# A change to a kernel

A Trainium2 kernel in Tile. Each change is traced through the code before it is run; then its result is given, and at the end why.

## The inputs

From the reference program:

~~~python
D_MODEL = 1024
BATCH = 1
SEQ = 256
DEPTH = 1
D_MIX = D_MODEL
HEAD_DIM = 64
D_ATTN = D_MIX // 2
D_CONV = D_MIX - D_ATTN
N_HEADS = D_ATTN // HEAD_DIM
N_KV = 2
HPG = N_HEADS // N_KV
KV_DIM = N_KV * HEAD_DIM
N_MIX_GROUPS = D_MIX // HEAD_DIM
CONV_WIDTH = 3
CMP_LEN = 32
CMP_STRIDE = 16
CMP_HIDDEN = 256
SLC_LEN = 64
N_SELECT = 16
WINDOW = 512
Q_BLOCK = 128
N_BUCKETS = 32
MAX_DISTANCE = 128
N_GROUPS = 8
EXPERTS_PER_GROUP = 8
N_EXPERTS = N_GROUPS * EXPERTS_PER_GROUP
TOP_K = 2
D_EXPERT = D_MODEL // 2
MOE_BLOCK = 128
FORCED_SCORE = 1e4
EPS = 1e-6
N_IN = D_ATTN + 6 * KV_DIM + 3 * N_HEADS + 3 * D_CONV
DEPTH_2 = 2
GRID_W = 64
CTX_LEN = 256
FOURIER_HEADS = 4
FOURIER_HEAD_DIM = D_MODEL // 8
FOURIER_WIDTH = FOURIER_HEADS * FOURIER_HEAD_DIM
N_Q_HEADS = (D_MODEL // 2) // HEAD_DIM
N_KV_HEADS = 2
GQA_GROUP = N_Q_HEADS // N_KV_HEADS
ATTN_WIDTH = N_Q_HEADS * HEAD_DIM
KV_WIDTH = N_KV_HEADS * HEAD_DIM
Q_END = FOURIER_WIDTH + ATTN_WIDTH
WINDOW_2 = 128
def setup_inputs(seed=0):
    out = dict(first_inputs(seed))
    for name, value in second_inputs(seed + 1).items():
        if name != "x":
            out[name + "_2"] = value
    return out
def setup_inputs(seed=0):
    import zlib
    import numpy as np
    out = dict(_drawn_inputs(seed))
    spreads = {}
    factors = {'b_ada': 3.81,
     'norm1_w': 5.698,
     'q_norm_w': 8.0,
     'k_norm_w': 8.0,
     'cmp_pos_k': 8.0,
     'cmp_pos_v': 3.447,
     'out_norm_w': 7.807,
     'norm2_w': 8.0,
     'b_group': 8.0,
     'b_expert': 8.0,
     'ctx_2': 3.863,
     'norm_mix_g_2': 10.471,
     'norm_ffn_g_2': 9.528,
     'attn_sink_2': 8.0,
     'ada_b_2': 2.675,
     'pool_scale_2': 5.573}
    for name, (base, spread) in spreads.items():
        noise = np.random.default_rng([zlib.crc32(name.encode()), seed]).standard_normal(out[name].shape)
        drawn = base * np.exp(spread * noise) if base else spread * noise
        out[name] = jnp.asarray(drawn.astype(out[name].dtype))
    for name, factor in factors.items():
        out[name] = (out[name] * factor).astype(out[name].dtype)
    return out
~~~

## The kernel

This version passes the check below. Parts that the changes do not touch are left out, as marked.

~~~python
import math
from contextlib import ExitStack
import numpy as np
import concourse.bass as bass
import concourse.tile as tile
from concourse import mybir
F32 = mybir.dt.float32
F32R = mybir.dt.float32r
I32 = mybir.dt.int32
AF = mybir.ActivationFunctionType
ALU = mybir.AluOpType
AX = mybir.AxisListType
P = 128
D = 1024
KT = 8
S = 256
H = 8
E = 64
FE = 512
FF = 2816
EPS = 1e-6
NEG = -1e30
NCMP = 15
SLOT = 32
PSUM = {"g": 3, "n": 1, "s": 2, "t": 1, "o": 1}
NQUAD = E // 4
ALL, LOW, HIGH = slice(0, P), slice(0, 64), slice(64, P)
FC = 256
NC = FF // FC
def _cols(a):
    a = np.asarray(a)
    return a.reshape(-1, P).T
class _Pack:
    def __init__(self):
        self.parts, self.at, self.n = [], {}, 0
    def add(self, name, a):
        a = np.asarray(a, np.float32)
        a = a.reshape(P, -1)
        self.at[name] = (self.n, a.shape[1])
        self.parts.append(a)
        self.n += a.shape[1]
    def array(self):
        return np.ascontiguousarray(np.concatenate(self.parts, axis=1))
def _mix_perm():
    p = []
    for i in range(4):
        p += list(range(64 * i, 64 * i + 64)) + list(range(256 + 64 * i, 256 + 64 * i + 64))
    return np.array(p + list(range(512, 1024)))
def _win_cols():
    q = _mix_perm()[:512]
    kv = [512 + 128 * j + np.arange(128) for j in range(6)]
    b, c, u = [1304 + 512 * j + np.arange(512) for j in range(3)]
    tiles = [kv[0], kv[1], q[0:128], q[128:256], q[256:384], q[384:512], kv[2], kv[4]]
    for t in range(4):
        s = slice(128 * t, 128 * t + 128)
        tiles += [u[s], c[s], b[s]]
    return np.concatenate(tiles)
def _val_cols():
    kv = [512 + 128 * j + np.arange(128) for j in (3, 5)]
    b, i, g = np.meshgrid(np.arange(3), np.arange(4), np.arange(2), indexing="ij")
    return np.concatenate(kv + [1280 + 3 * (4 * g + i).reshape(-1) + b.reshape(-1)])
def _t5_onehot():
    m = np.arange(512)
    delta = m - 255
    n = np.maximum(delta, 0)
    nf = np.maximum(n, 1).astype(np.float32)
    large = 16 + (np.log(nf / np.float32(16.0)) / np.float32(math.log(8.0)) * np.float32(16.0)).astype(np.int32)
    bucket = np.where(n < 16, n, np.minimum(large, 31))
    oh = np.zeros((P, 512), np.float32)
    ok = delta >= 0
    oh[bucket[ok], m[ok]] = 1.0
    oh[32, ~ok] = 1.0
    return oh
def _rope():
    pos = np.arange(S)
    inv = (10000.0 ** (-np.arange(16, dtype=np.float64) / 16)).astype(np.float32)
    row, col = (pos // 64).astype(np.float32), (pos % 64).astype(np.float32)
    ang = np.concatenate([row[:, None] * inv[None], col[:, None] * inv[None]], axis=-1)
    a = np.repeat(ang.T, 2, axis=0)
    a = np.concatenate([a, a], axis=0)
    swap = np.zeros((P, P), np.float32)
    i = np.arange(0, P, 2)
    swap[i + 1, i] = -1.0
    swap[i, i + 1] = 1.0
    return np.cos(a).astype(np.float32), np.sin(a).astype(np.float32), swap
def _dft():
    k = np.arange(128)
    a = 2 * np.pi * ((k[:, None] * k[None]) % 128) / 128
    n = np.arange(S)
    b = 2 * np.pi * ((n[:, None] * n[None]) % S) / S
    sc = 1.0 / math.sqrt(S * 128)
    c256 = (np.cos(b) * sc).reshape(2, P, S).transpose(1, 0, 2)
    s256 = (-np.sin(b) * sc).reshape(2, P, S).transpose(1, 0, 2)
    return np.concatenate([np.cos(a), np.sin(a)], 1), c256, s256
def _pool_mats():
    t = np.arange(S)
    m = []
    for w in (2, 4, 8, 16):
        lo, hi = np.clip(t - w // 2, 0, S), np.clip(t + w // 2, 0, S)
        inside = (t[:, None] >= lo[None]) & (t[:, None] < hi[None])
        m.append(inside / (hi - lo)[None] - np.eye(S))
    return np.stack(m).reshape(4, 2, P, S).transpose(2, 0, 1, 3).astype(np.float32)
# ... lines 103 to 132 left out
def _vectors(x):
# ... lines 134 to 136 left out
    v.add("qn", np.tile(x["q_norm_w"][0], 2)[:, None])
    v.add("kn", np.tile(x["k_norm_w"][0], (1, 2)).T)
# ... lines 139 to 156 left out
def _pack_inputs(x):
# ... lines 158 to 170 left out
    ins["cw1"] = np.stack([x["cmp_v_w1"][0], x["cmp_k_w1"][0]])
    for n in ("w1", "w3", "w2"):
        ins[n] = x[n][0]
    ins["ada_w_2"] = x["ada_w_2"]
    tiles = np.concatenate([np.arange(1024, 1280), 512 + _mix_perm()[:512], np.arange(512)])
# ... lines 176 to 186 left out
class _Net:
    def __init__(self, ctx, tc, a, at, dbg=None):
        self.ctx, self.tc, self.nc, self.a, self.dbg = ctx, tc, tc.nc, a, dbg
        self.cat, self.lat, self.vat = at
        pool = lambda n, b=1, **k: ctx.enter_context(tc.tile_pool(name=n, bufs=b, **k))
        self.keep = pool("keep")
        self.ring = pool("ring", 6)
        self.work = pool("work", 2)
        self.psp = pool("psp", 1, space=bass.MemoryType.PSUM)
        self.dram = pool("dram", 1, space=bass.MemoryType.DRAM)
        self.seq = 0
        self.stack = None
    def dump(self, name, ap):
        if self.dbg is not None and name in self.dbg:
            self.nc.gpsimd.dma_start(self.dbg[name], ap)
    def nm(self, s):
        self.seq += 1
        return f"{s}{self.seq}"
    def ps(self, tag="g"):
        return self.psp.tile([P, 512], F32, tag="ps" + tag, name=self.nm("ps"), bufs=PSUM[tag])
    def wk(self, cols, tag, bufs=None, dt=F32, shape=None):
        return self.work.tile(shape or [P, cols], dt, tag=tag, name=self.nm(tag), **({"bufs": bufs} if bufs else {}))
    def ph(self, cols, tag, bufs=1, shape=None, dt=F32):
        return self.phase_pool.tile(shape or [P, cols], dt, tag=tag, name=self.nm(tag), bufs=bufs)
    def phase(self, name):
        if self.stack is not None:
            self.stack.close()
        self.stack = ExitStack()
        self.phase_pool = self.stack.enter_context(self.tc.tile_pool(name=name, bufs=1, reuse_waits="tile"))
    def mid(self, name):
        return self.keep.tile([P, 3072], F32, tag="mid", name=name)
    def con(self, n):
        o, w = self.cat[n]
        return self.cont[:, o:o + w]
    def late(self, n):
        o, w = self.lat[n]
        return self.latet[:, o:o + w]
    def vec(self, n):
        o, w = self.vat[n]
        return self.vect[:, o:o + w]
    def wslot(self, src, view=None):
        t = self.ring.tile([P, 4096], F32, tag="w", name=self.nm("w"))
        shape = src.shape
        n = int(np.prod(shape[1:]))
        dst = t[:, :n]
        if len(shape) == 3:
            dst = dst.rearrange("p (a b) -> p a b", a=shape[1])
        elif len(shape) == 4:
            dst = dst.rearrange("p (a b c) -> p a b c", a=shape[1], b=shape[2])
        self.nc.sync.dma_start(dst, src)
        return dst
    @staticmethod
    def at(x, k):
        return x[k] if isinstance(x, list) else x[:, k, :]
    def mm(self, *a, **k):
        self.nc.tensor.matmul(*a, **k)
    def setup(self):
        nc, a = self.nc, self.a
        cond = self.keep.tile([P, 24], F32, name="cond")
        nc.sync.dma_start(cond, a["cond"])
        self.wslots = [self.wslot(self.ada_rows(a["w_ada"], 1, 0))]
        self.cont = self.keep.tile([P, a["con"].shape[1]], F32, name="cont")
        nc.sync.dma_start(self.cont, a["con"])
        self.vect = self.keep.tile([P, a["vec"].shape[1]], F32, name="vect")
        self.x = self.keep.tile([P, KT, S], F32, name="x")
# ... lines 252 to 256 left out
        self.eps = self.keep.tile([P, 1], F32, name="eps")
        nc.vector.memset(self.eps, EPS)
        self.mod0 = self.keep.tile([P, 48], F32, name="mod0")
        self.mod2 = self.keep.tile([P, 96], F32, name="mod2")
        self.modc = self.keep.tile([P, 16], F32, name="modc")
        sil = self.sil = self.keep.tile([P, 24], F32, name="sil")
        nc.scalar.activation(sil, cond, AF.Silu)
        self.lnexp()
        self.st0 = self.keep.tile([P, KT, 32], F32, name="st0")
        nc.vector.tensor_copy(self.st0, sil[:, 0:8, None].to_broadcast([P, KT, 32]))
        self.st2 = self.keep.tile([P, KT, 32], F32, name="st2")
# ... lines 268 to 271 left out
    def ada_rows(w, i, h):
        return w[512 * h:512 * h + 512, D * i:D * i + D].rearrange("(k p) f -> p k f", p=P)
    def ada(self, w, i, st, bias, outs, slots=None, tag="g"):
# ... lines 275 to 293 left out
    def ada0(self, i, slots=None, tag="g"):
        o = slice(8 * i, 8 * i + 8)
        self.ada(self.a["w_ada"], i, self.st0, self.vec("b_ada")[:, o], [(0, self.mod0[:, o])], slots, tag)
# ... lines 297 to 320 left out
    def gemv2(self, layer, i):
        o = 48 * layer + 8 * i
        return self.gemv(self.a["ada_w_2"][layer], D * i, self.sil[:, 8:16], self.vec("ada_b_2")[:, o:o + 8],
                         self.mod2[:, o:o + 8])
    def lnexp(self):
        self.tc.keep_in_program_order(self.nc.scalar.preload_act_table_set("natural_log_exp_and_others"))
    def rstd(self, out, ps):
        self.nc.scalar.activation(out, ps, AF.Ln, bias=self.eps)
        self.nc.scalar.activation(out, out, AF.Exp, scale=-0.5)
# ... lines 330 to 357 left out
    def bias_rows(self):
        nc = self.nc
        rel = self.ph(H, "rel")
        nc.vector.tensor_copy(rel, self.vec("rel"))
        nc.vector.memset(rel[32:33, :], NEG)
        ps = self.ps()
        self.mm(ps[:H, :], lhsT=rel[:33, :], rhs=self.t5[:33, :], start=True, stop=True)
        row = self.wk(512, "ada")
        nc.vector.tensor_copy(row[:H, :], ps[:H, :])
        self.scr = self.dram.tile([H, 512], F32, name="biasrow")
        nc.scalar.dma_start(self.scr, row[:H, :])
    def bias_table(self):
        nc, scr = self.nc, self.scr
        self.T = self.mid("T").rearrange("p (h j) -> p h j", h=H)
        t = self.wk(0, "mix", 1, shape=[P, KT * S])[:, :1536].rearrange("p (h j) -> p h j", h=4)
        for i in range(2):
            nc.scalar.dma_start(t, bass.AP(tensor=scr.tensor, offset=scr.offset + 2048 * i, ap=[[1, P], [512, 4], [1, 384]]))
            nc.vector.tensor_copy(self.T[:, 4 * i:4 * i + 4, :], t[:, :, ::-1])
    def fgemm(self, out, wt, hT):
        for k in range(KT):
            self.mm(out, lhsT=wt[:, P * k:P * k + P], rhs=self.at(hT, k), start=k == 0, stop=k == KT - 1)
# ... lines 379 to 394 left out
    def win_slot(self, c):
        return self.wslot(self.a["win"][4 * c:4 * c + 4].rearrange("t p k f -> p t (k f)"))
    def proj(self):
# ... lines 398 to 445 left out
        A = self.ph(0, "A", shape=[P, 4, S]).rearrange("p c (i b j) -> p c i b j", i=2, j=8)
# ... lines 447 to 489 left out
    def compress(self):
        nc = self.nc
        w1 = self.cw1t
        ps = self.ps("s")
        for j in range(16):
            half, jj = divmod(j, 8)
            for c in range(4):
                self.mm(ps[32 * c:32 * c + NCMP, :S], lhsT=self.A[:, c, half, half:half + NCMP, jj],
                        rhs=w1[c // 2][:, j, :], start=j == 0, stop=j == 15, tile_position=(0, 32 * c))
        g = self.ph(S, "cg")
        nc.gpsimd.memset(g, 0.0)
# ... lines 501 to 541 left out
    def mixnorm(self, t):
        o = self.mix[:, t, :]
        self.headnorm(o, self.vec("outn")[:, t:t + 1], [(ALL, o)])
# ... lines 545 to 569 left out
    def attend(self, i, qt, po):
        nc = self.nc
        nk = P * (qt + 1)
        q = self.qT[:, i, P * qt:P * qt + P]
        off = P * (1 - qt)
        p = self.ph(0, "prob", 2, shape=[P, 4, S])[:, :, :nk]
        st = self.ph(0, "pst", 4, shape=[P, 3, 4])
        if qt == 0:
            ps = self.ps("s")
            self.mm(ps, lhsT=q, rhs=self.kz[:, :, :nk], start=True, stop=True)
            src = [ps[:, nk * j:nk * j + nk] for j in range(4)]
        else:
            src = []
            for g in range(2):
                ps = self.ps("s")
                self.mm(ps, lhsT=q, rhs=self.kz[:, 2 * g:2 * g + 2, :], start=True, stop=True)
                src += [ps[:, :S], ps[:, S:]]
        for j in range(4):
            nc.vector.tensor_tensor_reduce(p[:, j], src[j], self.T[:, 2 * i + j // 2, off:off + nk], -1.0, 3e38,
                                           ALU.add, ALU.min, st[:, 0, j:j + 1])
            nc.scalar.activation(p[:, j], p[:, j], AF.Exp, bias=st[:, 0, j:j + 1], scale=-1.0, accum_out=st[:, 1, j:j + 1])
        nc.vector.reciprocal(st[:, 2], st[:, 1])
        nc.vector.tensor_tensor(st[:, 2].rearrange("p (g b) -> p g b", g=2), st[:, 2].rearrange("p (g b) -> p g b", g=2),
                                self.gate[:, qt, 1:3, 2 * i:2 * i + 2].rearrange("p b g -> p g b"), ALU.mult)
        for j in range(4):
            nc.vector.tensor_scalar(p[:, j], p[:, j], st[:, 2, j:j + 1], None, ALU.mult)
        self.mm(po, lhsT=self.vcz[32 * i:32 * i + 32].rearrange("p g d -> p (g d)"), rhs=self.p3T[qt][32 * i:32 * i + 32, :],
                start=True, stop=False, tile_position=(32 * i, 0), skip_group_check=True)
        last = 2 * (qt + 1) - 1
        pts = []
        for g in range(2):
            if qt == 1 or g == 0:
                pt = self.ps("t")
            for b in range(2):
                for kt in range(qt + 1):
                    c = len(pts) % 4
                    nc.tensor.transpose(pt[:, P * c:P * c + P], p[:, 2 * g + b, P * kt:P * kt + P], self.con("ident"))
                    pts.append((g, b, kt))
            if len(pts) == 4:
                pT = self.ph(512, "probT", 2)
                nc.scalar.activation(pT, pt, AF.Copy)
                for n, (gg, b, kt) in enumerate(pts):
                    self.mm(po[64 * gg:64 * gg + 64], lhsT=self.vt[:, kt, b, 64 * gg:64 * gg + 64], rhs=pT[:, P * n:P * n + P],
                            start=False, stop=2 * kt + b == last + kt, tile_position=(0, 64 * gg), skip_group_check=True)
                pts = []
    def attention(self, fill):
        self.p3T = [None, None]
        with self.tc.high_priority():
            for qt in range(2):
                self.cmp_softmax(qt)
        for i in range(4):
            with self.tc.high_priority():
                po = self.ps("o")
                for qt in range(2):
                    self.attend(i, qt, po[:, P * qt:P * qt + P])
                self.nc.vector.tensor_copy(self.mix[:, i, :], po[:, :S])
                self.mixnorm(i)
            for f, *args in fill[i]:
                f(*args)
    def mix_out(self, wt, gate):
        for t in range(KT):
            ps = self.ps()
            self.fgemm(ps[:, :S], wt[t], self.mix)
            self.nc.vector.scalar_tensor_tensor(self.x[:, t, :], ps[:, :S], gate[:, t:t + 1], self.x[:, t, :],
                                                ALU.mult, ALU.add)
    def first_mixer(self):
        m = self.mod0
        self.proj()
        self.bias_table()
        self.dump("T", self.T)
        self.mix = self.wk(0, "mix", 1, shape=[P, KT, S])
        self.compress()
        self.dump("qT", self.qT)
        self.attention([[(self.conv, 0), (self.conv, 1)], [(self.conv, 2), (self.ada0, 2)],
                        [(self.conv, 3), (self.ada0, 3), (self.ada2, 0)], [(self.ada2, 1), (self.ada0, 4), (self.context,)]])
        self.dump("mix", self.mix)
        wt = []
        for c in range(2):
            t = self.wslot(self.a["wout"][4 * c:4 * c + 4].rearrange("t p k f -> p t (k f)"))
            wt += [t[:, i, :] for i in range(4)]
        self.mix_out(wt, m[:, 16:24])
        self.dump("x1", self.x)
    def argmax(self, l, nm):
        nc = self.nc
        n = l.shape[-1]
        t = self.ph(0, nm + "t", 1, shape=[P, 2, n])
        nc.vector.tensor_scalar(t, l, 0.0, -100.0, ALU.is_ge, ALU.mult)
        nc.vector.tensor_tensor(t, t, self.con("iota")[:, None, :n].to_broadcast([P, 2, n]), ALU.add)
        m = self.ph(0, nm + "m", 1, shape=[P, 2, 1])
        nc.vector.tensor_reduce(m, t, AX.X, ALU.min)
        o = self.ph(0, nm + "o", 1, shape=[P, 2, n])
        nc.vector.tensor_tensor(o, t, m.to_broadcast([P, 2, n]), ALU.is_equal)
        return o
    def submax(self, l, nm):
        nc = self.nc
        n = l.shape[-1]
        m = self.ph(0, nm + "x", 1, shape=[P, 2, 1])
        nc.vector.tensor_reduce(m, l, AX.X, ALU.max)
        d = self.ph(0, nm + "d", 1, shape=[P, 2, n])
        nc.vector.tensor_tensor(d, l, m.to_broadcast([P, 2, n]), ALU.subtract)
        return m, d
    def route(self, h2T):
        nc = self.nc
        wr = self.vec("wr").rearrange("p (k c) -> p k c", k=KT)
        lg = self.ph(0, "lg", 1, shape=[P, 2, 72])
        for t in range(2):
            ps = self.ps()
            for k in range(KT):
                self.mm(ps[:, :72], lhsT=h2T[:, k, P * t:P * t + P], rhs=wr[:, k, :], start=k == 0, stop=k == KT - 1)
            nc.vector.tensor_tensor(lg[:, t, :], ps[:, :72], self.vec("rb"), ALU.add)
        _, dg = self.submax(lg[:, :, 0:8], "rg")
        og = self.argmax(dg, "rg")
        ex = self.ph(0, "rgex", 1, shape=[P, 2, 8])
        nc.scalar.activation(ex, dg, AF.Exp)
        gp = self.ph(0, "rgp", 1, shape=[P, 2, 1])
        nc.vector.tensor_reduce(gp, ex, AX.X, ALU.add)
        nc.vector.reciprocal(gp, gp)
        sel = self.ph(0, "rsel", 1, shape=[P, 2, 8, 8])
        for t in range(2):
            nc.vector.tensor_tensor(sel[:, t], lg[:, t, 8:72].rearrange("p (g e) -> p g e", g=8),
                                    og[:, t, :, None].to_broadcast([P, 8, 8]), ALU.mult)
        ei = self.ph(0, "rei", 1, shape=[P, 2, 8])
        nc.vector.tensor_reduce(ei, sel.rearrange("p t g e -> p t e g"), AX.X, ALU.add)
        _, d1 = self.submax(ei, "r1")
        o1 = self.argmax(d1, "r1")
        e2 = self.ph(0, "re2", 1, shape=[P, 2, 8])
        nc.vector.scalar_tensor_tensor(e2, o1, NEG, d1, ALU.mult, ALU.add)
        m2, d2 = self.submax(e2, "r2")
        o2 = self.argmax(d2, "r2")
        w = self.ph(0, "rw", 1, shape=[P, 2, 3])
        nc.scalar.activation(w[:, :, 2:3], m2, AF.Exp)
        nc.vector.tensor_scalar(w[:, :, 0:1], w[:, :, 2:3], 1.0, None, ALU.add)
        nc.vector.reciprocal(w[:, :, 0:1], w[:, :, 0:1])
        nc.vector.tensor_tensor(w[:, :, 0:1], w[:, :, 0:1], gp, ALU.mult)
        nc.vector.tensor_tensor(w[:, :, 1:2], w[:, :, 0:1], w[:, :, 2:3], ALU.mult)
        for o, i in ((o1, 0), (o2, 1)):
            nc.vector.tensor_tensor(ex if i == 0 else e2, o, w[:, :, i:i + 1].to_broadcast([P, 2, 8]), ALU.mult)
        nc.vector.tensor_tensor(ex, ex, e2, ALU.add)
        nc.vector.tensor_tensor(o1, o1, o2, ALU.add)
        A = self.ph(0, "rA", 1, shape=[P, 2, E])
        self.W = self.keep.tile([P, 2, E], F32, name="W")
        for t in range(2):
            for dst, src in ((A, o1), (self.W, ex)):
                nc.vector.tensor_tensor(dst[:, t].rearrange("p (g e) -> p g e", g=8),
                                        og[:, t, :, None].to_broadcast([P, 8, 8]),
                                        src[:, t, None, :].to_broadcast([P, 8, 8]), ALU.mult)
        self.R = self.keep.tile([P, 2, E], F32, name="R")
        for t in range(2):
            ps = self.ps()
            for u in range(t + 1):
                self.mm(ps[:, :E], lhsT=self.con("tri" if u == t else "one1"), rhs=A[:, u], start=u == 0, stop=u == t)
            nc.vector.scalar_tensor_tensor(self.R[:, t], A[:, t], -1000.0, ps[:, :E], ALU.mult, ALU.add)
        ps = self.ps()
        for t in range(2):
            self.mm(ps[:, :E], lhsT=self.con("one1"), rhs=A[:, t], start=t == 0, stop=t == 1)
        c = self.ph(12, "rc", 1)
        nc.vector.tensor_reduce(c[:, 0:1], ps[:, :E], AX.X, ALU.max)
        nc.vector.tensor_scalar(c[:, 1:8], self.con("iota")[:, 1:8], float(SLOT), None, ALU.mult)
        nc.vector.tensor_scalar(c[:, 1:8], c[:, 1:8], c[:, 0:1], None, ALU.is_lt)
        nc.vector.tensor_reduce(c[:, 8:9], c[:, 1:8], AX.X, ALU.add)
        self.extra = self.keep.tile([P, 1], I32, name="extra")
        nc.vector.tensor_copy(self.extra, c[:, 8:9])
    def quad_gather(self, q, R):
        nc = self.nc
        es = slice(4 * q, 4 * q + 4)
        oh = self.ph(0, "oh", 2, shape=[P, 2, 4, SLOT])
        nc.vector.tensor_tensor(oh, R[:, :, es, None].to_broadcast([P, 2, 4, SLOT]),
                                self.slots[:, None, None, :].to_broadcast([P, 2, 4, SLOT]), ALU.is_equal)
        ow = self.ph(0, "ow", 2, shape=[P, 2, 4, SLOT])
        nc.vector.tensor_tensor(ow, oh, self.W[:, :, es, None].to_broadcast([P, 2, 4, SLOT]), ALU.mult)
        xg = self.ph(0, "xg", 2, shape=[P, KT, P])
        for half in range(2):
            ps = self.ps()
            for k in range(4):
                for t in range(2):
                    self.mm(ps[:, P * k:P * k + P], lhsT=self.h2tok[:, t, 4 * half + k::KT],
                            rhs=oh[:, t].rearrange("p e s -> p (e s)"), start=t == 0, stop=t == 1)
            nc.scalar.activation(xg[:, 4 * half:4 * half + 4, :], ps.rearrange("p (k s) -> p k s", k=4), AF.Copy)
        pt = self.ps()
        for t in range(2):
            nc.tensor.transpose(pt[:, P * t:P * t + P], ow[:, t].rearrange("p e s -> p (e s)"), self.con("ident"))
        owT = self.ph(S, "owT", 2)
        nc.vector.tensor_copy(owT, pt[:, :S])
        return xg, owT
    def quad_h(self, w, xg, ps):
        for k in range(KT):
            for j in range(4):
                self.mm(ps[32 * j:32 * j + 32, :], lhsT=xg[:, k, 32 * j:32 * j + 32], rhs=w(j, k),
                        start=k == 0, stop=k == KT - 1, tile_position=(0, 32 * j))
    def load_experts(self, n, q):
        k = 4 if n == "w2" else 8
        m = k // 4
        src = self.a[n][4 * q:4 * q + 4].rearrange("e (p c k) f -> p c e (k f)", c=4, k=m)
        t = [self.wslot(src[:, c]).rearrange("p e (k f) -> p e k f", k=m) for c in range(4)]
        return lambda j, k: t[k // m][:, j, k % m, :]
    def piece_experts(self, n, q):
        k = 4 if n == "w2" else 8
        def get(j, kk):
            src = self.a[n][4 * q + j].rearrange("(p k) f -> p k f", k=k)[:, kk, :]
            t = self.ph(D, "piece", 4)[:, :src.shape[-1]]
            self.nc.sync.dma_start(t, src)
            return t
        return get
    def quad(self, q, R, load):
        nc = self.nc
        w = [load(n, q) for n in ("w1", "w3", "w2")]
        xg, owT = self.quad_gather(q, R)
        p1, p3 = self.ps("s"), self.ps("s")
        self.quad_h(w[0], xg, p1)
        g = self.ph(FE, "g", 2)
        nc.scalar.activation(g, p1, AF.Silu)
        if q == NQUAD - 1:
            self.lnexp()
        self.quad_h(w[1], xg, p3)
        nc.vector.tensor_tensor(g, g, p3, ALU.mult)
        pt = self.ps()
        for f in range(4):
            nc.tensor.transpose(pt[:, P * f:P * f + P], g[:, f::4], self.con("ident"))
        gT = self.ph(FE, "gT", 2).rearrange("p (f s) -> p f s", f=4)
        nc.scalar.activation(gT, pt.rearrange("p (f s) -> p f s", f=4), AF.Copy)
        y = self.ph(D, "y", 2)
        py = [self.ps("t"), self.ps("o")]
        for f in range(4):
            for j in range(4):
                wt = w[2](j, f)
                for n in range(2):
                    self.mm(py[n][32 * j:32 * j + 32, :], lhsT=gT[:, f, 32 * j:32 * j + 32],
                            rhs=wt[:, 512 * n:512 * n + 512], start=f == 0, stop=f == 3, tile_position=(0, 32 * j))
        nc.scalar.activation(y[:, :512], py[0], AF.Copy)
        nc.vector.tensor_copy(y[:, 512:], py[1])
        for t in range(KT):
            ps = self.ps()
            self.mm(ps[:, :S], lhsT=y[:, P * t:P * t + P], rhs=owT, start=True, stop=True)
            nc.vector.scalar_tensor_tensor(self.x[:, t, :], ps[:, :S], self.mod0[:, 40 + t:41 + t], self.x[:, t, :],
                                           ALU.mult, ALU.add)
    def experts(self):
        nc = self.nc
        m = self.mod0
        h2T = self.ph(0, "hT", shape=[P, KT, S])
        self.norm_mod(self.x, self.vec("norm2_w"), m[:, 24:32], m[:, 32:40], h2T)
        self.dump("h2T", h2T)
        self.slots = self.keep.tile([P, SLOT], F32, name="slots")
        nc.vector.tensor_scalar(self.slots, self.con("iota")[:, :SLOT], -1000.0, None, ALU.add)
        self.route(h2T)
        self.h2tok = self.mid("h2tok")[:, :2 * D].rearrange("p (t d) -> p t d", t=2)
        for t in range(2):
            for half in range(2):
                ps = self.ps("s")
                for k in range(4):
                    nc.tensor.transpose(ps[:, P * k:P * k + P], h2T[:, 4 * half + k, P * t:P * t + P], self.con("ident"))
                nc.scalar.activation(self.h2tok[:, t, 512 * half:512 * half + 512], ps, AF.Copy)
        self.dump("R", self.R)
        self.dump("W", self.W)
    def overflow(self):
        nc, tc = self.nc, self.tc
        R = self.ph(0, "R2", shape=[P, 2, E])
        nc.vector.tensor_copy(R, self.R)
        n = nc.values_load(self.extra[0:1, 0:1], min_val=0, max_val=7)
        with tc.For_i(0, n, 1):
            nc.vector.tensor_scalar(R, R, float(-SLOT), None, ALU.add)
            for q in range(NQUAD):
                self.quad(q, R, self.piece_experts)
    def load_late(self):
        nc = self.nc
        self.latet = self.mid("latet")[:, :self.a["late"].shape[1]]
        nc.scalar.dma_start(self.latet, self.a["late"])
    def ada2(self, i):
        o = slice(8 * i, 8 * i + 8)
        self.ada(self.a["ada_w_2"][0], i, self.st2, self.vec("ada_b_2")[:, o], [(0, self.mod2[:, o]), (16, self.modc[:, o])])
    def m2(self, layer, i):
        o = 48 * layer + 8 * i
        return self.mod2[:, o:o + 8]
    def v2(self, n, layer):
        return self.vec(n)[:, 8 * layer:8 * layer + 8]
    def token_major(self, out, h, wt, tag="g"):
        ps = self.ps(tag)
        for t in range(2):
            for k in range(KT):
                self.mm(ps[:, P * t:P * t + P], lhsT=self.at(h, k)[:, P * t:P * t + P], rhs=wt[:, P * k:P * k + P],
                        start=k == 0, stop=k == KT - 1)
        self.nc.vector.tensor_copy(out, ps[:, :S].rearrange("p (t d) -> p t d", t=2))
    @staticmethod
    def steps(gens):
        for g in gens:
            yield from g
    def context(self):
        nc = self.nc
        ctx = []
        for i, tag in enumerate(("raw", "A")):
            t = self.ph(0, tag, shape=[P, 4, S])
            nc.scalar.dma_start(t, self.a["ctxT"][:, 4 * i:4 * i + 4, :])
            ctx += [t[:, k, :] for k in range(4)]
        self.norm_mod(ctx, self.v2("norm_mix_g_2", 0), self.modc[:, 0:8], self.modc[:, 8:16], ctx)
        self.ctx_n = ctx
    def context_kv(self):
        nc, ctx = self.nc, self.ctx_n
        t = self.wslot(self.a["win2"][0:2].rearrange("t p k f -> p t (k f)"))
        self.kall = self.keep.tile([P, 2, 2, S], F32, name="kall")
        nc.gpsimd.memset(self.kall, 0.0)
        self.vall = self.keep.tile([P, 2, 2, P], F32, name="vall")
        ps = self.ps("t")
        self.fgemm(ps[:, :S], t[:, 0, :], ctx)
        for g, rows in enumerate((LOW, HIGH)):
            nc.vector.tensor_copy(self.kall[rows, g, 1, :], ps[rows, :S])
        self.token_major(self.vall[:, 1], ctx, t[:, 1, :], "o")
    def rope(self, outs, ps, scale):
        nc = self.nc
        q = self.ph(S, "rq", 2)
        nc.scalar.activation(q, ps, AF.Copy, scale=scale)
        pr = self.ps()
        self.mm(pr[:, :S], lhsT=self.late("swap"), rhs=q, start=True, stop=True)
        t = self.ph(S, "rt", 2)
        nc.vector.tensor_tensor(t, pr[:, :S], self.late("sin"), ALU.mult)
        nc.vector.tensor_tensor(q, q, self.late("cos"), ALU.mult)
        for rows, out in outs:
            nc.vector.tensor_tensor(out, q[rows], t[rows], ALU.add)
    def fourier(self, i, h):
        nc = self.nc
        ps = self.ps()
        self.fgemm(ps[:, :S], self.w2t[6 + i], h)
        f = self.ph(S, "ff", 2)
        nc.scalar.activation(f, ps[:, :S], AF.Copy)
        pz = self.ps()
        for t in range(2):
            self.mm(pz[:, S * t:S * t + S], lhsT=f[:, P * t:P * t + P], rhs=self.late("cs128"), start=True, stop=True)
        z = self.ph(512, "fz", 2)
        nc.vector.tensor_copy(z, pz)
        po = self.ps()
        n = 0
        for t in range(2):
            for j, m in enumerate(("c256", "s256")):
                self.mm(po[:, :S], lhsT=z[:, S * t + P * j:S * t + P * j + P],
                        rhs=self.late(m)[:, S * t:S * t + S], start=n == 0, stop=n == 3)
                n += 1
        nc.scalar.activation(self.mix[:, i, :], po[:, :S], AF.Copy)
    def attend2(self, i, qt, po):
        nc = self.nc
        p = self.ph(0, "p2", 2, shape=[P, 2, 512])
        st = self.ph(0, "p2st", 4, shape=[P, 3, 2])
        sink = self.vec("sink")[:, 2 * i:2 * i + 2]
        for g in range(2):
            ps = self.ps("s")
            self.mm(ps, lhsT=self.qT[:, i, P * qt:P * qt + P], rhs=self.kall[:, g].rearrange("p a k -> p (a k)"),
                    start=True, stop=True)
            nc.vector.tensor_tensor_reduce(p[:, g], ps, self.mask[:, qt, :], -1.0, self.nsink[:, 2 * i + g:2 * i + g + 1],
                                           ALU.add, ALU.min, st[:, 0, g:g + 1])
            nc.scalar.activation(p[:, g], p[:, g], AF.Exp, bias=st[:, 0, g:g + 1], scale=-1.0, accum_out=st[:, 1, g:g + 1])
        nc.vector.tensor_tensor(st[:, 2], sink, st[:, 0], ALU.add)
        nc.scalar.activation(st[:, 2], st[:, 2], AF.Exp)
        nc.vector.tensor_tensor(st[:, 1], st[:, 1], st[:, 2], ALU.add)
        nc.vector.reciprocal(st[:, 2], st[:, 1])
        pTs = []
        for g in range(2):
            for h in range(2):
                eng = nc.gpsimd if h else nc.vector
                eng.tensor_scalar(p[:, g, S * h:S * h + S], p[:, g, S * h:S * h + S], st[:, 2, g:g + 1], None, ALU.mult)
            pt = self.ps("t")
            for k in range(4):
                nc.tensor.transpose(pt[:, P * k:P * k + P], p[:, g, P * k:P * k + P], self.con("ident"))
            pT = self.ph(512, "p2T", 4)
            nc.scalar.activation(pT, pt, AF.Copy)
            pTs.append(pT)
        for k in range(4):
            for g in range(2):
                self.mm(po[64 * g:64 * g + 64], lhsT=self.vall[:, k // 2, k % 2, 64 * g:64 * g + 64],
                        rhs=pTs[g][:, P * k:P * k + P], start=k == 0, stop=k == 3, tile_position=(0, 64 * g),
                        skip_group_check=True)
    def attention2(self, fills):
        nc = self.nc
        self.mask = self.ph(0, "mask", shape=[P, 2, 512])
        nc.gpsimd.memset(self.mask, 0.0)
        nc.gpsimd.tensor_copy(self.mask[:, 0, P:2 * P], self.late("wm0"))
        nc.gpsimd.tensor_copy(self.mask[:, 1, 0:P], self.late("wm1"))
        self.nsink = self.ph(H, "nsink")
        nc.vector.tensor_scalar(self.nsink, self.vec("sink"), -1.0, None, ALU.mult)
        for i in range(4):
            with self.tc.high_priority():
                po = self.ps("o")
                for qt in range(2):
                    self.attend2(i, qt, po[:, P * qt:P * qt + P])
                nc.vector.tensor_copy(self.mix[:, 4 + i, :], po[:, :S])
            fills[i]()
    def even(self):
        nc, a = self.nc, self.a
        t = self.wslot(a["win2"][0:2].rearrange("t p k f -> p t (k f)"))
        self.w2t = [t[:, i, :] for i in range(2)]
        for c in range(2):
            t = self.wslot(a["win2"][2 + 4 * c:6 + 4 * c].rearrange("t p k f -> p t (k f)"))
            self.w2t += [t[:, i, :] for i in range(4)]
        h = self.ph(0, "h", shape=[P, KT, S])
        self.norm_mod(self.x, self.v2("norm_mix_g_2", 0), self.m2(0, 0), self.m2(0, 1), h)
        self.mix = self.wk(0, "mix", 1, shape=[P, KT, S])
        self.qT = self.ph(0, "qT", shape=[P, 4, S])
        ps = self.ps()
        self.fgemm(ps[:, :S], self.w2t[0], h)
        self.rope([(LOW, self.kall[LOW, 0, 0, :]), (HIGH, self.kall[HIGH, 1, 0, :])], ps[:, :S], 1.0)
        self.token_major(self.vall[:, 0], h, self.w2t[1])
        for i in range(4):
            ps = self.ps()
            self.fgemm(ps[:, :S], self.w2t[2 + i], h)
            self.rope([(ALL, self.qT[:, i, :])], ps[:, :S], 0.125)
        def fill(i):
            self.fourier(i, h)
            if i < 3:
                for _ in self.gemv2(0, 2 + i):
                    pass
        self.attention2([lambda i=i: fill(i) for i in range(4)])
        self.dump("mix2", self.mix)
        wt = []
        for c in range(2):
            t = self.wslot(a["wout2"][4 * c:4 * c + 4].rearrange("t p k f -> p t (k f)"))
            wt += [t[:, i, :] for i in range(4)]
        self.mix_out(wt, self.m2(0, 2))
        self.dump("x3", self.x)
    def split(self, hi, lo, src, n=1):
        nc = self.nc
        w = src.shape[-1] // n
        for i in range(n):
            s = slice(w * i, w * i + w)
            nc.scalar.activation(hi[:, s], src[:, s], AF.Copy)
            nc.vector.tensor_tensor(lo[:, s], src[:, s], hi[:, s].bitcast(F32), ALU.subtract)
    def split2(self, src, eng):
        hi, lo = [self.ph(1024, n, 4, dt=F32R) for n in ("whi", "wlo")]
        self.nc.scalar.activation(hi, src, AF.Copy)
        eng.tensor_tensor(lo, src, hi.bitcast(F32), ALU.subtract)
        return hi, lo
    def ffn(self, layer, fill=iter(())):
        nc, a = self.nc, self.a
        xh = self.wk(0, "mix", 1, shape=[P, KT, S], dt=F32R)
        xl = self.keep.tile([P, KT, S], F32R, tag="mid", name=self.nm("xl"))
        self.norm_mod(self.x, self.v2("norm_ffn_g_2", layer), self.m2(layer, 3), self.m2(layer, 4), parts=(xh, xl))
        py = [[self.ps("s") for _ in range(2)], [self.ps("t"), self.ps("o")]]
        for c in range(NC):
            w = self.wslot(a["f13"][layer, c])
            if c % 2 == 0:
                n = min(2, NC - c)
                w2 = self.wslot(a["f2"][layer, c:c + n].rearrange("c j p d -> p (c j) d"))
            ph = [self.ps() for _ in range(2)]
            for q in range(4):
                wh, wl = self.split2(w[:, 1024 * q:1024 * q + 1024], nc.vector)
                for kk in range(2):
                    k = 2 * q + kk
                    for t in range(2):
                        st = slice(P * t, P * t + P)
                        hi, lo = [ww[:, 512 * kk:512 * kk + 512] for ww in (wh, wl)]
                        self.mm(ph[t], lhsT=xh[:, k, st], rhs=hi, start=k == 0, stop=False)
                        self.mm(ph[t], lhsT=xh[:, k, st], rhs=lo, start=False, stop=False)
                        self.mm(ph[t], lhsT=xl[:, k, st], rhs=hi, start=False, stop=k == KT - 1)
            pt = self.ps("n")
            for t in range(2):
                g = self.ph(FC, "fg", 2)
                nc.scalar.activation(g, ph[t][:, :FC], AF.Silu)
                if c == NC - 1 and t == 1:
                    self.lnexp()
                nc.vector.tensor_tensor(g, g, ph[t][:, FC:], ALU.mult)
                for j in range(2):
                    nc.tensor.transpose(pt[:, S * j + P * t:S * j + P * t + P], g[:, P * j:P * j + P], self.con("ident"))
            gh = self.ph(512, "gh", 2, dt=F32R)
            gl = self.ph(512, "gl", 2, dt=F32R)
            self.split(gh, gl, pt)
            ws = [self.split2(w2[:, 2 * (c % 2) + j, :], nc.gpsimd) for j in range(2)]
            for n in range(2):
                for j in range(2):
                    for t in range(2):
                        s = slice(S * j + P * t, S * j + P * t + P)
                        for x, ww in ((gh, 0), (gh, 1), (gl, 0)):
                            self.mm(py[t][n], lhsT=x[:, s], rhs=ws[j][ww][:, 512 * n:512 * n + 512],
                                    start=c + j == 0 and x is gh and ww == 0, stop=c == NC - 1 and j == 1 and x is gl)
            for _ in range(2 if c else 0):
                next(fill, None)
        for _ in fill:
            pass
        for n in range(2):
            y = [self.wk(512, "ada") for _ in range(2)]
            for t in range(2):
                nc.scalar.activation(y[t], py[t][n], AF.Copy)
            for k in range(4):
                ps = self.ps()
                for t in range(2):
                    nc.tensor.transpose(ps[:, P * t:P * t + P], y[t][:, P * k:P * k + P], self.con("ident"))
                kk = 4 * n + k
                nc.vector.scalar_tensor_tensor(self.x[:, kk, :], ps[:, :S], self.m2(layer, 5)[:, kk:kk + 1],
                                               self.x[:, kk, :], ALU.mult, ALU.add)
    def pool_mixer(self):
        nc = self.nc
        pw = self.wslot(self.a["pool_w"])
        pm = self.wslot(self.a["pmat"])
        h = self.ph(0, "ph", shape=[P, KT, S])
        self.norm_mod(self.x, self.v2("norm_mix_g_2", 1), self.m2(1, 0), self.m2(1, 1), h)
        sc = self.ph(KT, "psc")
        nc.vector.tensor_tensor(sc, self.vec("ps"), self.m2(1, 2), ALU.mult)
        u = self.ph(0, "pu", shape=[P, 4, 2, 256])
        for g in range(4):
            ps = self.ps()
            for t in range(2):
                for c in range(2):
                    self.mm(ps[:, S * t:S * t + S], lhsT=h[:, 2 * g + c, P * t:P * t + P], rhs=pw[:, g, c, :],
                            start=c == 0, stop=c == 1)
            if g % 2:
                nc.scalar.activation(u[:, g].rearrange("p t d -> p (t d)"), ps, AF.Copy)
            else:
                nc.vector.tensor_copy(u[:, g].rearrange("p t d -> p (t d)"), ps)
        for k in range(KT):
            g, j = divmod(k, 2)
            ps = self.ps("s")
            for t, cols in enumerate((slice(0, S), slice(P - 8, S))):
                self.mm(ps[:, cols], lhsT=u[:, g, t, P * j:P * j + P], rhs=pm[:, g, t, cols], start=t == 0, stop=t == 1)
            nc.vector.scalar_tensor_tensor(self.x[:, k, :], ps[:, :S], sc[:, k:k + 1], self.x[:, k, :],
                                           ALU.mult, ALU.add)
    def finish(self, out):
        nc = self.nc
        r = self.norm(self.x)
        o = self.wk(0, "mix", 1, shape=[P, KT, S])
        for k in range(KT):
            nc.vector.scalar_tensor_tensor(o[:, k, :], self.x[:, k, :], self.vec("fg")[:, k:k + 1], r, ALU.mult, ALU.mult)
            if k % 2:
                (nc.sync if k % 4 == 1 else nc.scalar).dma_start(out[:, k - 1:k + 1, :], o[:, k - 1:k + 1, :])
    def run(self, out):
        self.phase("front")
        self.setup()
        self.first_mixer()
        self.experts()
        self.context_kv()
        self.ada0(5, tag="s")
        self.phase("moe")
        for q in range(NQUAD):
            if q == NQUAD // 2:
                self.overflow()
            if q == NQUAD - 1:
                self.load_late()
            self.quad(q, self.R, self.load_experts)
        self.dump("x2", self.x)
        self.phase("even")
        self.even()
        self.phase("ffn0")
        self.ffn(0, self.steps(self.gemv2(*a) for a in ((0, 5), (1, 0), (1, 1), (1, 2), (1, 3), (1, 4))))
        self.dump("x4", self.x)
        self.phase("odd")
        self.pool_mixer()
        self.dump("x5", self.x)
        self.phase("ffn1")
        self.ffn(1, self.steps([self.gemv2(1, 5)]))
        self.dump("x6", self.x)
        self.finish(out)
        self.stack.close()
def kernel(**inputs):
    import concourse.bacc as _bacc
    from concourse.bass_utils import run_bass_kernel_spmd as _run
    arrays, at = _pack_inputs(inputs)
    nc = _bacc.Bacc("TRN2", target_bir_lowering=False, num_devices=1)
    aps = {}
    for name, a in arrays.items():
        aps[name] = nc.dram_tensor(f"in_{name}", a.shape, mybir.dt.from_np(a.dtype), kind="ExternalInput").ap()
    out = nc.dram_tensor("out_0", (P, KT, S), F32, kind="ExternalOutput").ap()
    with tile.TileContext(nc, schedule_with_timeline_sim=True) as tc:
        with ExitStack() as ctx:
            _Net(ctx, tc, aps, at).run(out)
    r = _run(nc, [{f"in_{k}": a for k, a in arrays.items()}], core_ids=[0])
    o = r.results[0]["out_0"]
    return np.ascontiguousarray(o.transpose(1, 0, 2).reshape(D, S).T)[None]
~~~

## The check

Each version is built for the chip and then run in the instruction-level simulator with its race detector on. The run must end, and the outputs must be finite and agree with the reference within bounds. A version can fail by a data race, a semaphore race, a deadlock, NaN or inf, wrong values, a read of memory that it has not written, or a refusal by the build. The simulator fills memory that was never written with NaN and refuses most reads of bytes that still belong to an earlier tile. Tile gives a tile its slot at its first write; tiles of one tag take their slots in the order in which the code first writes them, while other ready work may be reordered; a deadlock over slots is found when the kernel is built. The race detector takes semaphore waits and drains, with what follows from them, as order. Queue order serves between TensorE's matmuls and transposes, except in the row-tile case below; on another engine it does not order a compute instruction's write after an earlier compute instruction's read, whatever the distance. It also counts as data races, when nothing orders them, two engines on one PSUM bank and 32-partition quadrant, reads included; two matmuls from different row tiles of one tiling mode into one bank and quadrant; and two Pool instructions in which different Q7 cores both read or both write the same 16 partitions, the cores being counted from each operand's start partition. A wait on an engine's compute instruction covers its earlier compute instructions. Most reads of SBUF or PSUM bytes last written under another tensor's name are refused, padding included.

## Change 1, to the kernel above

~~~diff
--- before.py
+++ after.py
@@ -770,10 +770,12 @@
             self.nc.sync.dma_start(t, src)
             return t
         return get
-    def quad(self, q, R, load):
-        nc = self.nc
-        w = [load(n, q) for n in ("w1", "w3", "w2")]
-        xg, owT = self.quad_gather(q, R)
+    def quad_start(self, q, R, load):
+        return [load("w1", q)], self.quad_gather(q, R)
+    def quad(self, q, R, load, start=None):
+        nc = self.nc
+        w, (xg, owT) = start or self.quad_start(q, R, load)
+        w += [load(n, q) for n in ("w3", "w2")]
         p1, p3 = self.ps("s"), self.ps("s")
         self.quad_h(w[0], xg, p1)
         g = self.ph(FE, "g", 2)
@@ -1093,11 +1095,13 @@
         self.ada0(5, tag="s")
         self.phase("moe")
         for q in range(NQUAD):
+            start = None
             if q == NQUAD // 2:
+                start = self.quad_start(q, self.R, self.load_experts)
                 self.overflow()
             if q == NQUAD - 1:
                 self.load_late()
-            self.quad(q, self.R, self.load_experts)
+            self.quad(q, self.R, self.load_experts, start)
         self.dump("x2", self.x)
         self.phase("even")
         self.even()
~~~

### Trace

1. Hunks, in the diff's order.
 - `quad_start(q, R, load)` is new. It returns `[load("w1", q)]` and the `(xg, owT)` of `quad_gather`. It touches ring tag `w` (6 slots of 16 KiB), phase tags `oh`, `ow`, `xg`, `owT` (2 slots each) and PSUM tag `g` (3 banks).
 - `quad` takes `start=None`, unpacks it or calls `quad_start`, then appends the `w3` and `w2` loaders.
 - `run` sets `start`, and at q = 8 calls `quad_start` with `self.R` and `load_experts` before `overflow()`, then hands it to `quad`.

2. Python shapes. `start or self.quad_start(...)` sees None or a non-empty tuple. `w` is a one-element list, and `w += [...]` makes it [w1, w3, w2], so `w[0]`, `w[1]`, `w[2](j, f)` keep their meaning. `overflow` passes three arguments, so start is None there and `load("w1", q)` returns the lazy `get`. No operand, engine or shape is new.

3. Ordinary trips, q = 0. The gather now stands between the w1 loads and the w3 loads. w1 takes 4 of 6 ring slots; w3 takes the other 2, and its third piece waits for a w1 piece to be released. That release follows `self.quad_h(w[0], xg, p1)`, which needs only w1 and xg. The w2 pieces then wait on w1 and w3 pieces, read by the two `quad_h` calls. The first-write order in tag `w` is still w1, w3, w2; no cycle arises.

4. At q = 8, before the loop. w1(8) takes ring slots as q = 7's pieces are released, all by work written before the loop. The gather writes oh, ow, xg, owT; oh and ow have their last reads in the gather itself. Held through the loop are 4 ring slots, one xg slot and one owT slot.

5. Question: does the loop body need ring slots? Its loader is `piece_experts`, which writes `self.ph(D, "piece", 4)`. No `wslot` call is reached inside `For_i`, so the 4 held slots starve nothing.

6. Question: do the body's sixteen quads deadlock on xg or owT, each with 2 slots and one held until after the loop? Slots come from a free pool. The body's q = 0 takes the other xg slot once q = 7's is released, before the loop. The body's q = 1 waits for q = 0's xg, last read in `self.quad_h(w[1], xg, p3)`, written earlier. A middle trip, q = 8 of the body, waits on q = 7 of the body likewise, and q = 15 on q = 14. owT waits for the eight `rhs=owT` matmuls of the preceding quad, also earlier. One free slot serves, with less overlap. Strict rotation would instead ask q = 1 of the body for the held slot and make a cycle, but slots are taken from whatever is free.

7. PSUM with a single free xg slot. The next gather's bank in tag `g` waits to be emptied into xg, which waits on the second `quad_h`. The preceding quad's later `g` banks (pt and eight ps) are first written before that gather's banks by the order within a tag, so the gather cannot take the last bank ahead of them. `s`, `t`, `o` are not held by `quad_start`.

8. Question: does the loop spoil what q = 8 gathered? The body decrements `R`, the tile `R2`, copied by `nc.vector.tensor_copy(R, self.R)`. `self.R`, `self.W`, `self.h2tok` and `self.slots` are only read. The body adds into `self.x`, and quad 8 adds afterwards as before. The held xg, owT and w1 are fully written before the loop and live under their own tiles until quad 8 reads them, so neither NaN fill nor stale bytes are met, whether the loop runs 0 or 7 times.

9. Engines at the boundary. w1's sync DMAs precede the loop and their readers follow it. Tile orders readers after the writes; the Trainium skill says only the full DMA count means landed, and Tile's wait covers that. How the builder resets these semaphores at the back edge is not printed and is not guessed.

10. `load_late` at q = 15 still precedes `quad(15)`, whose start is None, so h2tok's readers and latet's write are as before. Space: no tag or buffer count grows.

11. Weighing. No fault was found. The riskiest access is the read of the held xg and owT after a loop reusing their tags; the free-pool second slot, with reads like `self.quad_h(w[1], xg, p3)` releasing it inside the body, closes it. The residual risk is a slot deadlock at build. The forecast is a pass.

Verdict before the run: it passes the check (chance of passing: 77 in 100).

### Result

The version deadlocked.

~~~text
DeadlockException: Deadlock detected!
Tile latet_9801 (needed by I-9802, InstDMACopy from kernel.py::837) is waiting for a slot of tag 'mid' of pool 'keep' (bufs=1); all of that tag's slots are held by h2tok_1581.
Tile w2276_8506 (needed by I-8507, InstDMACopy from kernel.py::236) is waiting for a slot of tag 'w' of pool 'ring' (bufs=6); all of that tag's slots are held by w2274_8502, w2275_8504, w614_3202, w615_3204, w616_3206, w617_3208.
Tile xg628_3273 (needed by I-3256, BassTileLoopBlock from kernel.py::830) is waiting for a slot of tag 'xg' of pool 'moe' (bufs=2); only 1 of that tag's slots is held (by xg620_3214), but this control-flow block can't start until as many are free as its body uses.
If the tiles on a line above must be live at the same time, raise bufs= for their tag or give some of them another tag.
  line 1128, in kernel: with tile.TileContext(nc, schedule_with_timeline_sim=True) as tc:
~~~

## Trying a fix

The xg line is the root: the loop block needs as many free slots of tag `xg` in pool `moe` as its body uses, 2, while xg620_3214 holds one. At q = 8 the added `quad_start` writes that tile before `overflow()`, and its last reader, `quad_h(w[1], xg, p3)`, follows the loop. Loop and release therefore wait on each other; step 6 wrongly let the body run on one slot. The ring and `mid` lines follow: w614 to w617, likely w1 of q = 8, and h2tok are released only after the loop. `owT` has the same slip. The repair is to hold both results outside the body's tags. More `bufs` could raise the body's use and costs space; the `mix` slot is idle throughout the quads.

~~~diff
--- before.py
+++ after.py
@@ -730,5 +730,5 @@
         self.extra = self.keep.tile([P, 1], I32, name="extra")
         nc.vector.tensor_copy(self.extra, c[:, 8:9])
-    def quad_gather(self, q, R):
+    def quad_gather(self, q, R, held=None):
         nc = self.nc
         es = slice(4 * q, 4 * q + 4)
@@ -738,5 +738,8 @@
         ow = self.ph(0, "ow", 2, shape=[P, 2, 4, SLOT])
         nc.vector.tensor_tensor(ow, oh, self.W[:, :, es, None].to_broadcast([P, 2, 4, SLOT]), ALU.mult)
-        xg = self.ph(0, "xg", 2, shape=[P, KT, P])
+        if held is None:
+            xg = self.ph(0, "xg", 2, shape=[P, KT, P])
+        else:
+            xg = held[:, :D].rearrange("p (k s) -> p k s", k=KT)
         for half in range(2):
             ps = self.ps()
@@ -749,5 +752,5 @@
         for t in range(2):
             nc.tensor.transpose(pt[:, P * t:P * t + P], ow[:, t].rearrange("p e s -> p (e s)"), self.con("ident"))
-        owT = self.ph(S, "owT", 2)
+        owT = self.ph(S, "owT", 2) if held is None else held[:, D:D + S]
         nc.vector.tensor_copy(owT, pt[:, :S])
         return xg, owT
@@ -771,6 +774,6 @@
             return t
         return get
-    def quad_start(self, q, R, load):
-        return [load("w1", q)], self.quad_gather(q, R)
+    def quad_start(self, q, R, load, held=None):
+        return [load("w1", q)], self.quad_gather(q, R, held)
     def quad(self, q, R, load, start=None):
         nc = self.nc
@@ -1098,5 +1101,5 @@
             start = None
             if q == NQUAD // 2:
-                start = self.quad_start(q, self.R, self.load_experts)
+                start = self.quad_start(q, self.R, self.load_experts, self.wk(0, "mix", 1, shape=[P, KT * S]))
                 self.overflow()
             if q == NQUAD - 1:
~~~

Both xg and both owT slots can be free when the loop starts. The held views take 1024 + 256 of the 2048 columns in the existing `mix` slot, so no space is added; its earlier readers precede the quads and `even` takes it afterwards. All columns read are written by the gather. The main remaining risk is another tag or dependency over the loop that the first message hid; the other held tiles, in `w` and `mid`, are not allocated by the body. Chance of passing: 86 in 100.

The patched version passed the check.

The run confirms that with `xg` and `owT` of q = 8 kept in one `mix` tile, the block can start and the check passes; the patched version was not run on a chip. The patch cures the fault for the check, adds no slot and keeps the whole early start. The `mix` slot stays taken until quad 8's last `owT` matmul. Moving `owT` was not tested alone, so its need is not proven.

## Why change 1 failed

The deciding rule comes from the message: a control-flow block starts only when, for each tag, as many slots are free as the tiles first written in its body use. A slot held by a tile whose last reader stands behind the loop and waits for it cannot come free in time. Before the change every gather stood on the same side of `tc.For_i` as its readers, so both slots could be released before the loop began.

On a chip. The build stops while the instructions are being ordered, so no program exists and nothing reaches a chip.

The trace in hindsight. Step 6 asked the right question and closed it wrongly: "One free slot serves, with less overlap." It treated the body's tiles as if they were given slots one by one, as in straight-line code, although the loop is one block. The trace had the numbers: step 4 counted one `xg` and one `owT` held through the loop, and `self.ph(0, "xg", 2, ...)`, reached from `for q in range(NQUAD)` under `with tc.For_i(0, n, 1)`, shows the two slots. Comparing free with needed at `tc.For_i` would have shown the cycle.

Step 7 builds on the same single-slot picture. Step 5 holds: the body takes no ring slot, and the patched version relies on that for w1. Step 11 named the right access but closed it with a release inside the body, which has to start first.

To carry over. When a tile's first write stands ahead of a control-flow block such as a `tc.For_i` and its last read stands behind it, compare, for each tag of which the body first writes tiles, the slots left free with all the slots those tiles use; the block needs them free before it starts.
